# A change to a kernel

A Trainium2 kernel in Tile. Each change is traced through the code before it is run; then its result is given, and at the end why.

## The inputs

From the reference program:

~~~python
D_MODEL = 1024
BATCH = 1
SEQ = 256
DEPTH = 2
N_MIXERS = 2
GRID_W = 64
Q_BLOCK = 128
EPS = 1e-6
A_HEAD_DIM = 64
A_N_HEADS = D_MODEL // (2 * A_HEAD_DIM)
A_ROT = A_HEAD_DIM // 4
ROPE_THETA_1D = 500000.0
B_HEAD_DIM = 128
B_N_HEADS = D_MODEL // B_HEAD_DIM
B_N_KV = max(1, B_N_HEADS // 4)
B_GROUP = B_N_HEADS // B_N_KV
ROPE_THETA_AXIAL = 10000.0
D_FF = -(-8 * D_MODEL // (3 * 256)) * 256
N_A_LAYERS = (DEPTH + 1) // 2
N_B_LAYERS = DEPTH // 2
DEPTH_2 = 1
GMLP_WIDTH = 768
GMLP_GROUPS = 4
GMLP_GROUP_DIM = GMLP_WIDTH // GMLP_GROUPS
GMLP_CHUNK = 128
HEAD_DIM = 64
HEADS_PER_GROUP = 4
DILATED_GROUPS = ((128, 1), (512, 4), (2048, 16))
N_ATTN_GROUPS = 3
N_ATTN_HEADS = N_ATTN_GROUPS * HEADS_PER_GROUP
ATTN_WIDTH = N_ATTN_HEADS * HEAD_DIM
ATTN_OUT_WIDTH = HEADS_PER_GROUP * HEAD_DIM
ATTN_BLOCK = 128
ROPE_THETA = 500000.0
ROT_DIM = HEAD_DIM // 4
N_BRANCHES = 2
IN_WIDTH = 2 * GMLP_WIDTH + 3 * ATTN_WIDTH + N_BRANCHES * D_MODEL
D_FF_2 = 2816
def setup_inputs(seed=0):
    out = dict(first_inputs(seed))
    for name, value in second_inputs(seed + 1).items():
        if name != "x":
            out[name + "_2"] = value
    return out
def setup_inputs(seed=0):
    import zlib
    import numpy as np
    out = dict(_drawn_inputs(seed))
    spreads = {}
    factors = {'ada_b': 2.785,
     'norm1_g': 8.0,
     'norm2_g': 5.829,
     'a_lam_q1': 3.585,
     'a_lam_k1': 8.0,
     'a_lam_q2': 8.0,
     'a_subln_g': 8.0,
     'b_qnorm_g': 8.0,
     'b_knorm_g': 8.0,
     'mix_norm_g_2': 4.736,
     'gmlp_norm_g_2': 8.0,
     'ffn_norm_g_2': 10.926,
     'conv_b_2': 31.464,
     'final_norm_g_2': 8.064}
    for name, (base, spread) in spreads.items():
        noise = np.random.default_rng([zlib.crc32(name.encode()), seed]).standard_normal(out[name].shape)
        drawn = base * np.exp(spread * noise) if base else spread * noise
        out[name] = __import__('jax').numpy.asarray(drawn.astype(out[name].dtype))
    for name, factor in factors.items():
        out[name] = (out[name] * factor).astype(out[name].dtype)
    return out
~~~

## The kernel

This version passes the check below. Parts that the changes do not touch are left out, as marked.

~~~python
import math
from contextlib import ExitStack
import numpy as np
import concourse.bass as bass
import concourse.tile as tile
from concourse import mybir
from concourse._compat import with_exitstack
F32 = mybir.dt.float32
F32R = mybir.dt.float32r
I32 = mybir.dt.int32
AF = mybir.ActivationFunctionType
ALU = mybir.AluOpType
AX = mybir.AxisListType
PSUM = bass.MemoryType.PSUM
S = 256
UN = 1024
RB = 10
LIFT = 0
TM = 2
D = 1024
KC = 8
FC = 22
EPS = 1e-6
PI_LO = float(np.nextafter(np.float32(math.pi), np.float32(0)))
NEG = -1e30
COLS = {}
_n = 0
for _name, _w in (
    ("adab0", 48), ("adab1", 48), ("n1g0", 8), ("n1g1", 8), ("n2g0", 8), ("n2g1", 8),
    ("fing", 8), ("mixg", 8), ("ffng", 8), ("fin2g", 8), ("subg", 1), ("bs", 4),
    ("cw0", 22), ("cw1", 22), ("cw2", 22), ("cb", 22),
):
    COLS[_name] = (_n, _w)
    _n += _w
NCOL = _n
ROWS = {}
_n = 0
for _name, _w in (("lam", 256), ("qng", 128), ("kng", 128)):
    ROWS[_name] = (_n, _w)
    _n += _w
NROW = _n
CONS = {}
# ... lines 43 to 46 left out
NCON = _n
class Stream:
    def __init__(self, nc, units, raw_p, hi_p, lo_p, rb, ahead):
        self.nc, self.units = nc, units
        self.raw_p, self.hi_p, self.lo_p = raw_p, hi_p, lo_p
        self.rb, self.ahead = rb, ahead
        self.ndma = 0
        self.nconv = 0
        self.raw, self.hi, self.lo = {}, {}, {}
        self.cur = -1
    def dma(self, upto):
        while self.ndma <= min(upto, len(self.units) - 1):
            j = self.ndma
            ap = self.units[j]
            n = ap.shape[1]
            t = self.raw_p.tile([128, UN], F32, tag="raw", name="raw")
            self.last_dma = self.nc.sync.dma_start(out=t[:, :n], in_=ap)
            self.raw[j] = t
            self.ndma += 1
    def conv(self, upto, prefetch=True):
        while self.nconv <= min(upto, len(self.units) - 1):
# ... lines 68 to 70 left out
            hi = self.hi[j] = self.hi_p.tile([128, UN], F32R, tag="hi", name="hi")
            lo = self.lo[j] = self.lo_p.tile([128, UN], F32R, tag="lo", name="lo")
            raw = self.raw.pop(j)
            self.nc.scalar.copy(hi[:, :n], raw[:, :n])
            self.last_lo = self.nc.vector.tensor_tensor(lo[:, :n], raw[:, :n], hi[:, :n].bitcast(F32), op=ALU.subtract)
            self.nconv += 1
            if prefetch:
                self.dma(j + self.rb)
    def next_raw(self):
        self.cur += 1
        self.nconv += 1
        return self.raw.pop(self.cur)
    def next(self, prefetch=True):
        self.cur += 1
        self.conv(self.cur + (self.ahead if prefetch else 0), prefetch)
        return self.hi.pop(self.cur), self.lo.pop(self.cur)
class Lane:
    def __init__(self, tc, width, lift=0):
        self.tc, self.width, self.lift = tc, width, lift
        self.wait, self.act, self.done = [], [], set()
    def step(self, gen):
        with self.tc.high_priority(offset=min(self.lift, self.tc.cur_priority)) if self.lift else ExitStack():
            next(gen)
    def add(self, gen, deps=(), front=False):
        key = object()
        self.wait.insert(0 if front else len(self.wait), (key, gen, deps))
        return key
    def tick(self):
        for item in list(self.act):
            try:
                self.step(item[1])
            except StopIteration:
                self.act.remove(item)
                self.done.add(item[0])
        if len(self.act) < self.width:
            for item in self.wait:
                if all(d in self.done for d in item[2]):
                    self.wait.remove(item)
                    try:
                        self.step(item[1])
                        self.act.append(item[:2])
                    except StopIteration:
                        self.done.add(item[0])
                    break
    def busy(self):
        return bool(self.wait or self.act)
    def finish(self, keys):
        while not all(k in self.done for k in keys):
            self.tick()
@with_exitstack
def fused_blocks_kernel(ctx, tc, A, out):
    nc = tc.nc
    V, SC, T, G = nc.vector, nc.scalar, nc.tensor, nc.gpsimd
    uid = iter(range(1000))
    def pool(name, bufs=1, **kw):
        return ctx.enter_context(tc.tile_pool(name=name, bufs=bufs, **kw))
    cst = pool("cst")
    per = pool("per")
    raw_p = pool("rawp", RB)
    hi_p = pool("hip", 4)
    lo_p = pool("lop", 4)
    nrm = pool("nrm", 1)
    sq_p = pool("sqp", 3)
    mm_p = pool("mmp", 4, space=PSUM)
    at_p = pool("atp", 4, space=PSUM)
    class Phase:
        def __init__(self):
            self.st = ExitStack()
            self.pools = {}
        def __enter__(self):
            return self
        def __exit__(self, *a):
            return self.st.__exit__(*a)
        def tile(self, shape, dt, tag, bufs=1):
            if tag not in self.pools:
                self.pools[tag] = self.st.enter_context(tc.tile_pool(name=f"ph_{tag}_{next(uid)}", bufs=bufs))
            return self.pools[tag].tile(shape, dt, tag=tag, name=tag)
    def mmb():
        return mm_p.tile([128, 512], F32, tag="mm", name="mm")
    def atb():
        return at_p.tile([128, 512], F32, tag="at", name="at")
    def f32(ap):
        return ap.bitcast(F32)
    units = []
    def add_units(name, part=None):
        ap = A[name]
        for i in part or range(ap.shape[0]):
            if ap.shape[2] <= UN:
                units.append(ap[i])
                continue
            o = 0
            for k in (8, 7, 7):
                units.append(ap[i, :, o:o + k * 128])
                o += k * 128
    add_units("qkv0a")
    add_units("qkv0b")
    add_units("wo0")
    add_units("fin0")
    add_units("fout0")
    add_units("qkv1")
    add_units("wo1")
# ... lines 172 to 182 left out
    W = Stream(nc, units, raw_p, hi_p, lo_p, RB, 3)
    cb = cst.tile([128, D], F32, name="cb")
    nc.sync.dma_start(out=cb, in_=A["c"].broadcast_to([128, D]))
    cols = cst.tile([128, NCOL], F32, name="cols")
    SC.dma_start(out=cols, in_=A["cols"])
    x = per.tile([128, KC, S], F32, name="x")
    for i in range(0, KC, 4):
        nc.sync.dma_start(out=x[:, i:i + 4], in_=A["x"][:, i:i + 4])
    pos = cst.tile([128, 2], I32, name="pos")
    cons = cst.tile([128, NCON], F32, name="cons")
    rows = cst.tile([128, NROW], F32, name="rows")
    def late_inputs():
        nc.sync.dma_start(out=cons, in_=A["cons"])
        nc.sync.dma_start(out=rows, in_=A["rows"].broadcast_to([128, NROW]))
        nc.sync.dma_start(out=pos, in_=A["pos"])
    def col(name, i=0, n=None):
        o, w = COLS[name]
        return cols[:, o + i:o + (w if n is None else i + n)]
    def row(name):
        o, w = ROWS[name]
        return rows[:, o:o + w]
    def con(name):
        o, w = CONS[name]
        return cons[:, o:o + w]
    ident = con("ident")
    onesD = cst.tile([128, 128], F32, name="onesD")
    V.memset(onesD, 1.0 / D)
    ones128 = cst.tile([128, 128], F32, name="ones128")
    V.memset(ones128, 1.0 / 128)
    epsc = cst.tile([128, 1], F32, name="epsc")
    V.memset(epsc, EPS)
    hepsc = cst.tile([128, 1], F32, name="hepsc")
    V.memset(hepsc, -0.5 * EPS)
    mod = [cst.tile([128, 48], F32, name=f"mod{i}") for i in range(2)]
    ada_raw = {}
    early = ctx.enter_context(ExitStack())
    ada_p = early.enter_context(tc.tile_pool(name="adap", bufs=4))
    def ada_dma(l, u):
        t = ada_p.tile([128, D], F32, tag="ada", name="ada")
        with tc.issue_after(W.last_dma.ins) if W.ndma else ExitStack():
            nc.sync.dma_start(out=t, in_=A[f"ada{l}"][u])
        ada_raw[l, u] = t
    def ada_dot(l, u):
        w = ada_raw.pop((l, u))
        with tc.issue_after(W.last_lo.ins) if hasattr(W, "last_lo") else ExitStack():
            V.tensor_tensor_reduce(
                out=w, in0=w, in1=cb, scale=1.0, scalar=0.0, op0=ALU.mult, op1=ALU.add,
                accum_out=mod[l][:, u:u + 1],
            )
    adab = [col("adab0"), col("adab1")]
    modv = [cst.tile([128, 48], F32, name=f"modv{i}") for i in range(2)]
    def pair(t, base):
        return t[:, base:base + 16].rearrange("p (k two) -> p k two", two=2)
    def mod_shift_scale(l, base, g, k0, n):
        m, b, v = pair(mod[l], base), pair(adab[l], base), pair(modv[l], base)
        ks = slice(k0, k0 + n)
        V.tensor_tensor(v[:, ks, :], m[:, ks, :], b[:, ks, :], op=ALU.add)
        V.scalar_tensor_tensor(v[:, ks, 1], v[:, ks, 1], 1.0, g[:, ks], op0=ALU.add, op1=ALU.mult)
    def mod_gate(l, base, n=8):
        V.tensor_tensor(modv[l][:, base:base + n], mod[l][:, base:base + n], adab[l][:, base:base + n], op=ALU.add)
    def scale_col(l, base, k):
        return modv[l][:, base + 2 * k + 1:base + 2 * k + 2]
    def shift_col(l, base, k):
        return modv[l][:, base + 2 * k:base + 2 * k + 1]
    def gate_col(l, base, c):
        return modv[l][:, base + c:base + c + 1]
    tab = {"load": None, "used": []}
    def table(name):
        with ExitStack() as st:
            for i in tab["used"]:
                st.enter_context(tc.issue_after(i))
            tab["load"] = SC.preload_act_table_set(name).ins
        tab["used"] = [tab["load"]]
    def lut(*a, **k):
        with tc.issue_after(tab["load"]):
            i = SC.activation(*a, **k)
        tab["used"].append(i.ins)
        return i
    LNEXP, SILU, GELU, EXPTANH = "natural_log_exp_and_others", "silu_and_others", "gelu_and_others", "exp_and_others"
    def mm3(o, sh, sl, mh, ml, start, stop):
        T.matmul(o, lhsT=sh, rhs=mh, start=start, stop=False)
        T.matmul(o, lhsT=sh, rhs=ml, start=False, stop=False)
        T.matmul(o, lhsT=sl, rhs=mh, start=False, stop=stop)
    def rsqrt_refine(y, neg_half_a, tmp, out_y):
        V.tensor_tensor(tmp, y, y, op=ALU.mult)
        V.tensor_tensor(tmp, tmp, neg_half_a, op=ALU.mult)
        V.scalar_tensor_tensor(out_y, tmp, 1.5, y, op0=ALU.add, op1=ALU.mult)
    hh = per.tile([128, KC, S], F32R, name="hh")
    hl = per.tile([128, KC, S], F32R, name="hl")
    xa = per.tile([128, KC, S], F32, name="xa")
    nst = {}
    def norm_chunk(c, sq_scale_col=None):
        xc = x[:, c, :]
        if c == 0:
            nst["acc"] = nrm.tile([128, S], F32, tag="acc", name="acc")
            SC.activation(nst["acc"], xc, AF.Square)
        else:
            sq = sq_p.tile([128, S], F32, tag="sq", name="sq")
            SC.activation(sq, xc, AF.Square)
            if c < KC - 1:
                V.tensor_tensor(nst["acc"], nst["acc"], sq, op=ALU.add)
            else:
                nst["sq"] = sq
    def rstd_from(ss):
        y = nrm.tile([128, S], F32, tag="rs_y", name="rs_y")
        a = nrm.tile([128, S], F32, tag="rs_a", name="rs_a")
        tmp = nrm.tile([128, S], F32, tag="rs_t", name="rs_t")
        o = nrm.tile([128, S], F32, tag="rs_o", name="rs_o")
        lut(y, ss, AF.Ln, bias=epsc)
        lut(y, y, AF.Exp, scale=-0.5)
        V.tensor_scalar(a, ss, -0.5, -0.5 * EPS, op0=ALU.mult, op1=ALU.add)
        rsqrt_refine(y, a, tmp, o)
        return o
    def sum_sq():
        ss = atb()[:, :S]
        T.matmul(ss, lhsT=onesD, rhs=nst["acc"], start=True, stop=False)
        T.matmul(ss, lhsT=onesD, rhs=nst["sq"], start=False, stop=True)
        return ss
    def split_h(c, shift):
        t = xa[:, c, :]
        if shift is None:
            SC.copy(hh[:, c, :], t)
            V.tensor_tensor(hl[:, c, :], t, f32(hh[:, c, :]), op=ALU.subtract)
        else:
            SC.activation(hh[:, c, :], t, AF.Identity, bias=shift)
            V.scalar_tensor_tensor(
                hl[:, c, :], t, shift, f32(hh[:, c, :]), op0=ALU.add, op1=ALU.subtract
            )
    def update_x(c, ps, gate, a_col):
        if gate is None:
            V.tensor_tensor(x[:, c, :], ps, x[:, c, :], op=ALU.add)
        else:
            V.scalar_tensor_tensor(x[:, c, :], ps, gate, x[:, c, :], op0=ALU.mult, op1=ALU.add)
        norm_chunk(c)
        if a_col is not None:
            SC.activation(xa[:, c, :], x[:, c, :], AF.Copy, scale=a_col)
    def finish_norm(shift):
        r = rstd_from(sum_sq())
        for c in range(KC):
            V.tensor_tensor(xa[:, c, :], xa[:, c, :], r, op=ALU.mult)
            split_h(c, None if shift is None else shift(c))
    att = Lane(tc, 4, LIFT)
    ada = Lane(tc, 1)
    rate = [1.0, 0.0]
    def tick():
        att.tick()
        rate[1] += rate[0]
        while rate[1] >= 1.0:
            rate[1] -= 1.0
            ada.tick()
    need = {}
    def ada_job(l, us, after):
        def g():
            for i, u in enumerate(us):
                for v in us[i:i + 4]:
                    if (l, v) not in ada_raw:
                        ada_dma(l, v)
                ada_dot(l, u)
                yield
            after()
        return g()
    def evac_rope(ph, bank, cc, ss_):
        tm = ph.tile([128, 2, 4, 64], F32, "tm", TM)
        b = bank.rearrange("p (t n e) -> p t n e", t=2, n=4)
        SC.copy(tm[:, :, :, 16:], b[:, :, :, 16:])
        ra = ph.tile([128, 2, 4, 16], F32, "ra")
        rb = ph.tile([128, 2, 4, 16], F32, "rb")
# ... lines 350 to 360 left out
    def split_bank(bank, n, hi, lo):
        SC.copy(hi, bank[:, :n])
        V.tensor_tensor(lo, bank[:, :n], f32(hi), op=ALU.subtract)
    def trans2(ph, tm, tag, bufs=2):
        bk = atb()
        for j in range(2):
            for t in range(2):
                T.transpose(bk[:, j * 256 + t * 128:j * 256 + t * 128 + 128], tm[:, t, j * 128:(j + 1) * 128], ident)
        hi = ph.tile([128, 512], F32R, tag + "h", bufs)
        lo = ph.tile([128, 512], F32R, tag + "l", bufs)
        split_bank(bk, 512, hi, lo)
        return hi.rearrange("p (j q) -> p j q", j=2), lo.rearrange("p (j q) -> p j q", j=2)
    def trans2f(ph, tm, tag, bufs=2):
        bk = atb()
        for j in range(2):
            for t in range(2):
                T.transpose(bk[:, j * 256 + t * 128:j * 256 + t * 128 + 128], tm[:, t, j * 128:(j + 1) * 128], ident)
        o = ph.tile([128, 2, 256], F32, tag, bufs)
        SC.copy(o.rearrange("p j q -> p (j q)"), bk)
        return o
    def trans_wf(ph, p):
        bk = atb()
        for kt in range(2):
            for qt in range(2):
                T.transpose(bk[:, kt * 256 + qt * 128:kt * 256 + qt * 128 + 128], p[:, qt, kt * 128:kt * 128 + 128], ident)
        o = ph.tile([128, 2, 256], F32, "wT", 2)
        SC.copy(o.rearrange("p j q -> p (j q)"), bk)
        return o
    ropea_c = con("ropea")[:, 0:32].rearrange("p (t e) -> p t e", t=2)
    ropea_s = con("ropea")[:, 32:64].rearrange("p (t e) -> p t e", t=2)
    def proj_tok(bank):
        for u in range(2):
            wh, wl = W.next()
            w_h = wh.rearrange("p (k n) -> p k n", k=4)
            w_l = wl.rearrange("p (k n) -> p k n", k=4)
            for t in range(2):
                ts_ = slice(t * 128, t * 128 + 128)
                for k in range(4):
                    kk = 4 * u + k
                    mm3(bank[:, t * 256:t * 256 + 256], hh[:, kk, ts_], hl[:, kk, ts_], w_h[:, k], w_l[:, k],
                        kk == 0 and t == 0, kk == KC - 1 and t == 1)
            tick()
    def proj_feat(o, wh, wl, k0, kn, mh, ml, first, last):
        for k in range(kn):
            ks = slice(k * 128, k * 128 + 128)
            mm3(o, wh[:, ks], wl[:, ks], mh[:, k0 + k], ml[:, k0 + k], first and k == 0, last and k == kn - 1)
    def trans_w(ph, ws):
        bk = atb()
        for kt in range(2):
            for qt in range(2):
                T.transpose(bk[:, kt * 256 + qt * 128:kt * 256 + qt * 128 + 128], ws[qt][:, kt * 128:kt * 128 + 128], ident)
        hi = ph.tile([128, 512], F32R, "wTh", 2)
        lo = ph.tile([128, 512], F32R, "wTl", 2)
        split_bank(bk, 512, hi, lo)
        return hi.rearrange("p (j q) -> p j q", j=2), lo.rearrange("p (j q) -> p j q", j=2)
    def avmm(o, wT, vs, es):
        (wh_, wl_), (vh, vl) = wT, vs
        for kt in range(2):
            T.matmul(o, lhsT=vh[:, kt, es], rhs=wh_[:, kt], start=kt == 0, stop=False)
            T.matmul(o, lhsT=vh[:, kt, es], rhs=wl_[:, kt], start=False, stop=False)
            T.matmul(o, lhsT=vl[:, kt, es], rhs=wh_[:, kt], start=False, stop=kt == 1)
    def out_proj(oh, ol, hk, preps, l, gbase, abase):
        acc = None
        held = []
        for h in range(8):
            if acc is None:
                att.finish(preps)
                acc = [mmb() for _ in range(4)]
            att.finish([hk[h]])
            wh, wl = W.next()
            if h < 6:
                for c in range(KC):
                    cs = slice(c * 128, c * 128 + 128)
                    mm3(acc[c // 2][:, (c % 2) * 256:(c % 2) * 256 + 256], wh[:, cs], wl[:, cs], oh[:, h], ol[:, h], h == 0 and c % 2 == 0, False)
                tick()
            else:
                held.append((wh, wl))
        ada.finish([need[f"g1{l}"], need[f"s2{l}"]])
        rate[0] = 0.72
        for b in range(4):
            for c in (2 * b, 2 * b + 1):
                cs = slice(c * 128, c * 128 + 128)
                for j in range(2):
                    wh, wl = held[j]
                    mm3(acc[b][:, (c % 2) * 256:(c % 2) * 256 + 256], wh[:, cs], wl[:, cs], oh[:, 6 + j], ol[:, 6 + j], False, j == 1 and c % 2 == 1)
            for c in (2 * b, 2 * b + 1):
                update_x(c, acc[b][:, (c % 2) * 256:(c % 2) * 256 + 256], gate_col(l, gbase, c), scale_col(l, abase, c))
        tick()
    def ffn_in():
        b = mmb()
        for u in range(2):
            wh, wl = W.next()
            w_h = wh.rearrange("p (k s n) -> p k s n", k=4, s=2)
            w_l = wl.rearrange("p (k s n) -> p k s n", k=4, s=2)
            for k in range(4):
                kk = 4 * u + k
                for s in range(2):
                    mm3(b[:, s * 256:s * 256 + 256], w_h[:, k, s], w_l[:, k, s], hh[:, kk], hl[:, kk], kk == 0 and s == 0, kk == KC - 1 and s == 1)
            if u == 0:
                tick()
        return b
    def ffn_out(ffh, ffl, upd):
        for c in range(KC):
            b = atb()[:, :S]
            f = 0
            for n in (8, 7, 7):
                wh, wl = W.next()
                proj_feat(b, wh, wl, f, n, ffh, ffl, f == 0, f + n == FC)
                f += n
                if f < FC:
                    tick()
            upd(c, b)
            tick()
    def swiglu(upd, needs):
        table(SILU)
        with Phase() as ph:
            ffh = ph.tile([128, FC, S], F32R, "ffh")
            ffl = ph.tile([128, FC, S], F32R, "ffl")
            for f in range(FC):
                b = ffn_in()
                sg = ph.tile([128, S], F32, "sg", 2)
                pr = ph.tile([128, S], F32, "pr", 2)
                lut(sg, b[:, :S], AF.Silu)
                V.tensor_tensor(pr, b[:, S:], sg, op=ALU.mult)
                SC.copy(ffh[:, f], pr)
                V.tensor_tensor(ffl[:, f], pr, f32(ffh[:, f]), op=ALU.subtract)
                tick()
            ada.finish([need[n] for n in needs])
            table(LNEXP)
            ffn_out(ffh, ffl, upd)
    cc2 = cst.tile([128, 2, 16], F32, name="cc2")
    ss2 = cst.tile([128, 2, 16], F32, name="ss2")
    def rope_tables():
        rp = cst.tile([128, 2, 16], F32, name="rp")
        rn = cst.tile([128, 2, 16], F32, name="rn")
        rh = cst.tile([128, 2, 16], F32R, name="rh")
        rl = cst.tile([128, 2, 16], F32, name="rl")
        rm = cst.tile([128, 2, 16], F32, name="rm")
        posf = cst.tile([128, 2], F32, name="posf")
# ... lines 500 to 513 left out
        for _ in range(2):
# ... lines 515 to 519 left out
            for pc in pieces:
                for r_ in (f32(rh), rl):
                    V.tensor_scalar(rm, r_, -pc, None, op0=ALU.mult)
                    V.tensor_tensor(rp, rp, rm, op=ALU.add)
                yield
        V.tensor_scalar(rp, rp, PI_LO, -PI_LO, op0=ALU.min, op1=ALU.max)
        V.tensor_scalar(rm, rp, -1.0, None, op0=ALU.mult)
        V.tensor_tensor(rm, rm, rp, op=ALU.max)
# ... lines 528 to 531 left out
    table(SILU)
    lut(cb, cb, AF.Silu)
    table(LNEXP)
    def start_dma(k):
        if k < KC:
            ada_dma(0, 2 * k)
            ada_dma(0, 2 * k + 1)
            W.dma(2 * k + 1)
    start_dma(0)
    start_dma(1)
    ss0 = atb()[:, :S]
    for k in range(KC):
        SC.activation(xa[:, k, :], x[:, k, :], AF.Square)
        T.matmul(ss0, lhsT=onesD, rhs=xa[:, k, :], start=k == 0, stop=k == KC - 1)
    r0 = rstd_from(ss0)
    for k in range(KC):
        V.tensor_tensor(xa[:, k, :], x[:, k, :], r0, op=ALU.mult)
    def layer0():
        ph = Phase()
        banks = [mmb() for _ in range(4)] + [atb() for _ in range(4)]
        for k in range(KC):
            ada_dot(0, 2 * k)
            ada_dot(0, 2 * k + 1)
            start_dma(k + 2)
            if k == 3:
                late_inputs()
            mod_shift_scale(0, 0, col("n1g0"), k, 1)
            sc, sh = scale_col(0, 0, k), shift_col(0, 0, k)
            V.tensor_scalar(xa[:, k, :], xa[:, k, :], sc, sh, op0=ALU.mult, op1=ALU.add)
            SC.copy(hh[:, k, :], xa[:, k, :])
            V.tensor_tensor(hl[:, k, :], xa[:, k, :], f32(hh[:, k, :]), op=ALU.subtract)
            for g in range(2):
                w = W.next_raw()
                for t in range(2):
                    ts_ = slice(t * 128, t * 128 + 128)
                    for j in range(4):
                        T.matmul(banks[4 * g + j][:, t * 256:t * 256 + 256], lhsT=xa[:, k, ts_],
                                 rhs=w[:, j * 256:j * 256 + 256], start=k == 0 and t == 0, stop=k == KC - 1 and t == 1)
        for u in range(16, 16 + RB):
            W.dma(u)
            if u % 2 == 0 and (u - 16) // 2 < 3:
                ada_dma(0, u // 2 + 8)
        lamt = cst.tile([128, 8], F32, name="lamt")
        lj = cst.tile([128, 64], F32, name="lj")
# ... lines 576 to 582 left out
        gsub = cst.tile([128, 1], F32, name="gsub")
        V.tensor_scalar(gsub, col("subg"), 1.0 - LAM0, None, op0=ALU.mult)
        lut(lamt[:, 2:4], lamt[:, 0:2], AF.Exp)
        V.tensor_tensor(lamt[:, 4:5], lamt[:, 3:4], lamt[:, 2:3], op=ALU.subtract)
        V.tensor_scalar(lamt[:, 5:6], lamt[:, 4:5], -LAM0, None, op0=ALU.add)
        neglam = lamt[:, 5:6]
        oh = ph.tile([128, 8, S], F32R, "oh")
        ol = ph.tile([128, 8, S], F32R, "ol")
        grp = {}
        vts = {}
        def prep_a(g, q, k):
            qt = evac_rope(ph, q, ropea_c, ropea_s)
            kt = evac_rope(ph, k, ropea_c, ropea_s)
            yield
            grp[g] = trans2f(ph, qt, "qT", 4), trans2f(ph, kt, "kT", 4)
        def prep_v(g, v):
            vts[g] = ph.tile([128, 2, 256], F32, "vt", 4)
            SC.copy(vts[g].rearrange("p t e -> p (t e)"), v)
        def head_a(h):
            g, j = divmod(h, 2)
            qT, kT = grp[g]
            bks = [atb(), atb()]
            for qt in range(2):
                qs = slice(qt * 128, qt * 128 + 128)
                for c in range(2):
                    rs_ = slice(64 * c, 64 * c + 64)
                    T.matmul(bks[c][:, qt * 256:qt * 256 + 256], lhsT=qT[rs_, j, qs], rhs=kT[rs_, j], start=qt == 0, stop=qt == 1)
            st = ph.tile([128, 24], F32, "st", 4)
            p = ph.tile([128, 4, 256], F32, "p", 3)
            for c in range(2):
                V.tensor_reduce(st[:, 2 * c:2 * c + 2], bks[c].rearrange("p (q k) -> p q k", q=2), axis=AX.X, op=ALU.max)
            V.tensor_scalar(st[:, 4:8], st[:, 0:4], -0.125, None, op0=ALU.mult)
            for c in range(2):
                for qt in range(2):
                    i = 2 * c + qt
                    lut(p[:, i], bks[c][:, qt * 256:qt * 256 + 256], AF.Exp, bias=st[:, 4 + i:5 + i], scale=0.125,
                        accum_out=st[:, 8 + i:9 + i])
            V.reciprocal(st[:, 12:16], st[:, 8:12])
            V.tensor_scalar(st[:, 14:16], st[:, 14:16], neglam, None, op0=ALU.mult)
            for qt in range(2):
                SC.activation(p[:, 2 + qt], p[:, 2 + qt], AF.Copy, scale=st[:, 14 + qt:15 + qt])
                V.scalar_tensor_tensor(p[:, qt], p[:, qt], st[:, 12 + qt:13 + qt], p[:, 2 + qt], op0=ALU.mult, op1=ALU.add)
            yield
            wT = trans_wf(ph, p)
            yield
            while g not in vts:
                yield
            vt = vts[g]
            av = atb()[:, :256].rearrange("p (t e) -> p t e", t=2)
            for qt in range(2):
                for kt in range(2):
                    T.matmul(av[:, qt], lhsT=wT[:, kt, qt * 128:qt * 128 + 128], rhs=vt[:, kt, j * 128:j * 128 + 128],
                             start=qt == 0 and kt == 0, stop=qt == 1 and kt == 1)
            ao = ph.tile([128, 2, 128], F32, "ao", 2)
            for qt in range(2):
                SC.activation(ao[:, qt], av[:, qt], AF.Square, accum_out=st[:, 16 + qt:17 + qt])
            V.tensor_scalar(st[:, 16:18], st[:, 16:18], 1.0 / 128, EPS, op0=ALU.mult, op1=ALU.add)
            lut(st[:, 18:20], st[:, 16:18], AF.Ln)
            lut(st[:, 18:20], st[:, 18:20], AF.Exp, scale=-0.5)
            V.tensor_scalar(st[:, 16:18], st[:, 16:18], -0.5, None, op0=ALU.mult)
            rsqrt_refine(st[:, 18:20], st[:, 16:18], st[:, 20:22], st[:, 22:24])
            for qt in range(2):
                SC.activation(ao[:, qt], av[:, qt], AF.Copy, scale=st[:, 22 + qt:23 + qt])
            yield
            bk = atb()[:, :S]
            for qt in range(2):
                T.transpose(bk[:, qt * 128:qt * 128 + 128], ao[:, qt], ident)
            SC.activation(oh[:, h, :], bk, AF.Copy, scale=gsub)
            V.scalar_tensor_tensor(ol[:, h, :], bk, gsub, f32(oh[:, h, :]), op0=ALU.mult, op1=ALU.subtract)
        gk = {}
        hk = {}
        last = ()
        for g in range(4):
            for _ in prep_a(g, banks[g], banks[4 + g]):
                pass
        for h in range(8):
            hk[h] = att.add(head_a(h))
        att.tick()
        need["g10"] = ada.add(ada_job(0, list(range(16, 24)), lambda: mod_gate(0, 16)))
        need["s20"] = ada.add(ada_job(0, list(range(24, 40)), lambda: mod_shift_scale(0, 24, col("n2g0"), 0, 8)))
        need["g20"] = ada.add(ada_job(0, list(range(40, 48)), lambda: mod_gate(0, 40)))
        need["s11"] = ada.add(ada_job(1, list(range(0, 16)), lambda: mod_shift_scale(1, 0, col("n1g1"), 0, 8)))
        need["g11"] = ada.add(ada_job(1, list(range(16, 24)), lambda: mod_gate(1, 16)))
        need["s21"] = ada.add(ada_job(1, list(range(24, 40)), lambda: mod_shift_scale(1, 24, col("n2g1"), 0, 8)))
        need["g21"] = ada.add(ada_job(1, list(range(40, 48)), lambda: mod_gate(1, 40)))
        rate[0] = 1.2
        for g in range(4):
            b = mmb()
            proj_tok(b)
            prep_v(g, b)
        with ph:
            out_proj(oh, ol, hk, [], 0, 16, 24)
    layer0()
    finish_norm(lambda c: shift_col(0, 24, c))
    swiglu(lambda c, b: update_x(c, b, gate_col(0, 40, c), scale_col(1, 0, c)), ("g20", "s11"))
    finish_norm(lambda c: shift_col(1, 0, c))
    rb_c = con("ropeb")[:, 0:256].rearrange("p (t r e) -> p t r e", t=2, r=2)
    rb_s = con("ropeb")[:, 256:512].rearrange("p (t r e) -> p t r e", t=2, r=2)
    def layer1(ph):
        def norm_rope(bank, g):
            b = bank.rearrange("p (t n e) -> p t n e", t=2, n=2)
            tm = ph.tile([128, 2, 2, 128], F32, "tm", 2)
            st = ph.tile([128, 16], F32, "st2", 3)
            sqj = ph.tile([128, 128], F32, "sqj")
            for t in range(2):
                for n in range(2):
                    i = 2 * t + n
                    SC.activation(sqj, b[:, t, n], AF.Square, accum_out=st[:, i:i + 1])
            V.tensor_scalar(st[:, 4:8], st[:, 0:4], 1.0 / 128, EPS, op0=ALU.mult, op1=ALU.add)
            lut(st[:, 8:12], st[:, 4:8], AF.Ln)
            lut(st[:, 8:12], st[:, 8:12], AF.Exp, scale=-0.5)
            V.tensor_scalar(st[:, 4:8], st[:, 4:8], -0.5, None, op0=ALU.mult)
# ... lines 695 to 699 left out
            ra = ph.tile([128, 2, 2, 64], F32, "ra")
            rb = ph.tile([128, 2, 2, 64], F32, "rb")
# ... lines 702 to 713 left out
        def prep_k(bank):
            kt = norm_rope(bank, row("kng"))
            yield
            kv["k"] = trans2(ph, kt, "k1", 1)
        def prep_v(bank):
            vh = ph.tile([128, 2, 256], F32R, "v1h")
            vl = ph.tile([128, 2, 256], F32R, "v1l")
            split_bank(bank, 512, vh.rearrange("p t e -> p (t e)"), vl.rearrange("p t e -> p (t e)"))
            kv["v"] = vh, vl
            yield
        def prep_q(g, bank):
            qt = norm_rope(bank, row("qng"))
            yield
            grp[g] = trans2(ph, qt, "qT", 4)
        BS = 128 ** -0.5
        oh1 = ph.tile([128, 8, S], F32R, "oh")
        ol1 = ph.tile([128, 8, S], F32R, "ol")
        def head_b(h):
            g, j = divmod(h, 2)
            qh, ql = grp[g]
            kh, kl = kv["k"]
            vh, vl = kv["v"]
            n = h // 4
            bk = atb()
            p = ph.tile([128, 2, 256], F32, "p", 3)
            st = ph.tile([128, 8], F32, "st", 4)
            for qt in range(2):
                qs = slice(qt * 128, qt * 128 + 128)
                mm3(bk[:, qt * 256:qt * 256 + 256], qh[:, j, qs], ql[:, j, qs], kh[:, n], kl[:, n], True, True)
            V.tensor_reduce(st[:, 0:2], bk.rearrange("p (c k) -> p c k", c=2), axis=AX.X, op=ALU.max)
            V.tensor_scalar(st[:, 2:4], st[:, 0:2], -BS, None, op0=ALU.mult)
            for qt in range(2):
                lut(
                    p[:, qt], bk[:, qt * 256:qt * 256 + 256], AF.Exp, bias=st[:, 2 + qt:3 + qt], scale=BS,
                    accum_out=st[:, 4 + qt:5 + qt],
                )
            V.reciprocal(st[:, 6:8], st[:, 4:6])
            for qt in range(2):
                V.tensor_scalar(p[:, qt], p[:, qt], st[:, 6 + qt:7 + qt], None, op0=ALU.mult)
            yield
            wT = trans_w(ph, [p[:, 0], p[:, 1]])
            yield
            av = atb()[:, :S]
            avmm(av, wT, (vh, vl), slice(n * 128, n * 128 + 128))
            SC.copy(oh1[:, h, :], av)
            V.tensor_tensor(ol1[:, h, :], av, f32(oh1[:, h, :]), op=ALU.subtract)
        hk = {}
        qk_ = []
        b = mmb()
        proj_tok(b)
        kk = [att.add(prep_k(b))]
        b = mmb()
        proj_tok(b)
        kk.append(att.add(prep_v(b)))
        for g in range(4):
            b = mmb()
            proj_tok(b)
            q = att.add(prep_q(g, b), front=True)
            qk_.append(q)
            for j in range(2):
                hk[2 * g + j] = att.add(head_b(2 * g + j), (q, *kk))
        out_proj(oh1, ol1, hk, qk_, 1, 16, 24)
    with Phase() as ph1:
# ... lines 777 to 779 left out
    gfm = cst.tile([128, 8], F32, name="gfm")
    V.tensor_tensor(gfm, col("fing"), col("mixg"), op=ALU.mult)
    def upd_final(c, b):
# ... lines 783 to 787 left out
        if c == 0:
            nst["acc2"] = nrm.tile([128, S], F32, tag="acc2", name="acc2")
            SC.activation(nst["acc2"], xc, AF.Square)
        else:
            sq = sq_p.tile([128, S], F32, tag="sq", name="sq")
            SC.activation(sq, xc, AF.Square)
            if c < KC - 1:
                V.tensor_tensor(nst["acc2"], nst["acc2"], sq, op=ALU.add)
            else:
                nst["sq2"] = sq
    swiglu(upd_final, ("g21",))
    while ada.busy():
        ada.tick()
    early.close()
    s1 = sum_sq()
    s2 = atb()[:, :S]
    T.matmul(s2, lhsT=onesD, rhs=nst["acc2"], start=True, stop=False)
    T.matmul(s2, lhsT=onesD, rhs=nst["sq2"], start=False, stop=True)
    r1 = rstd_from(s1)
    r1s = nrm.tile([128, S], F32, tag="r1s", name="r1s")
    V.tensor_copy(r1s, r1)
    m2 = nrm.tile([128, S], F32, tag="m2", name="m2")
# ... lines 810 to 819 left out
    yah = ph2.tile([128, 6, S], F32R, "yah")
    yal = ph2.tile([128, 6, S], F32R, "yal")
    v2h = ph2.tile([128, 2, 768], F32R, "v2h")
    v2l = ph2.tile([128, 2, 768], F32R, "v2l")
    ybh = ph2.tile([128, 2, S], F32R, "ybh")
    ybl = ph2.tile([128, 2, S], F32R, "ybl")
    with Phase() as ph:
        wsm = ph.tile([128, 4, 128], F32, "wsm")
        wsh = ph.tile([128, 4, 128], F32R, "wsh")
        wsl = ph.tile([128, 4, 128], F32R, "wsl")
        gmg = ph.tile([128, 768], F32, "gmg")
# ... lines 831 to 837 left out
        vz = ph.tile([128, 2, 768], F32, "vz")
        uz = ph.tile([128, 2, 768], F32, "uz")
        vnh = ph.tile([128, 2, 768], F32R, "vnh")
        vnl = ph.tile([128, 2, 768], F32R, "vnl")
        table(GELU)
        for i in range(6):
            b = mmb()
            proj_tok(b)
            dst = (vz if i < 3 else uz)[:, :, (i % 3) * 256:(i % 3) * 256 + 256]
            lut(dst, b.rearrange("p (t n) -> p t n", t=2), AF.Gelu)
        def spatial():
            st = ph.tile([128, 16], F32, "st2")
            sj = ph.tile([128, 768], F32, "sj")
# ... lines 851 to 859 left out
            for t in range(2):
                V.scalar_tensor_tensor(vz[:, t], vz[:, t], st[:, 8 + t:9 + t], gmg, op0=ALU.mult, op1=ALU.mult)
                SC.copy(vnh[:, t], vz[:, t])
                V.tensor_tensor(vnl[:, t], vz[:, t], f32(vnh[:, t]), op=ALU.subtract)
                yield
            for g in range(4):
                bk = atb()
                o = bk[:, :384].rearrange("p (t n) -> p t n", t=2)
                gs = slice(g * 192, g * 192 + 192)
                mm3(o, wsh[:, g], wsl[:, g], vnh[:, :, gs], vnl[:, :, gs], True, True)
                V.scalar_tensor_tensor(uz[:, :, gs], o, col("bs", g, 1), uz[:, :, gs], op0=ALU.add, op1=ALU.mult)
                if g % 2:
                    yield
            for j in range(3):
                bk = atb()
                for i in range(2):
                    for t in range(2):
# ... lines 877 to 880 left out
                if j < 2:
                    yield
        sp = att.add(spatial())
        for i in range(3):
            b = mmb()
            proj_tok(b)
            bs3 = b.rearrange("p (t n) -> p t n", t=2)
            vs = slice(i * 256, i * 256 + 256)
            SC.copy(v2h[:, :, vs], bs3)
            V.tensor_tensor(v2l[:, :, vs], bs3, f32(v2h[:, :, vs]), op=ALU.subtract)
        att.finish([sp])
    def attention2(ph):
        qk2 = {}
        masks = ph.tile([128, 1152], F32, "masks")
        G.dma_start(out=masks, in_=A["masks"])
        mask0, mask1 = masks[:, 0:384], masks[:, 384:1152]
        def prep_c(p, g, bank):
            tm = evac_rope(ph, bank, cc2, ss2)
            yield
            bk = atb()
            for j in range(2):
                for t in range(2):
                    T.transpose(bk[:, j * 256 + t * 128:j * 256 + t * 128 + 128], tm[:, t, j * 128:(j + 1) * 128], ident)
            hi = ph.tile([128, 512], F32R, f"c{g}h")
            lo = ph.tile([128, 512], F32R, f"c{g}l")
            split_bank(bk, 512, hi, lo)
            qk2[p, g] = hi.rearrange("p (j q) -> p j q", j=2), lo.rearrange("p (j q) -> p j q", j=2)
        def slot_c(s):
            p, j = divmod(s, 2)
            rs_ = slice(64 * j, 64 * j + 64)
            st = ph.tile([128, 16], F32, "st2", 2)
            e0 = ph.tile([128, 384], F32, "e0")
            e1 = ph.tile([128, 768], F32, "e1")
            b0 = atb()
            for g in range(3):
                hi, lo = qk2[p, g]
                mm3(b0[:, g * 128:g * 128 + 256], hi[rs_, 0, 0:128], lo[rs_, 0, 0:128], hi[rs_, 1], lo[rs_, 1], True, True)
            V.tensor_tensor_reduce(out=e0, in0=b0[:, :384], in1=mask0, scale=1.0, scalar=-3e38, op0=ALU.add, op1=ALU.max,
                                   accum_out=st[:, 0:1])
            b1 = atb()
            b2 = atb()
            for g in range(3):
                hi, lo = qk2[p, g]
                o = b1[:, g * 256:g * 256 + 256] if g < 2 else b2[:, :256]
                mm3(o, hi[rs_, 0, 128:256], lo[rs_, 0, 128:256], hi[rs_, 1], lo[rs_, 1], True, True)
            V.tensor_tensor_reduce(out=e1[:, :512], in0=b1, in1=mask1[:, :512], scale=1.0, scalar=-3e38, op0=ALU.add,
                                   op1=ALU.max, accum_out=st[:, 1:2])
            V.tensor_tensor_reduce(out=e1[:, 512:], in0=b2[:, :256], in1=mask1[:, 512:], scale=1.0, scalar=-3e38,
                                   op0=ALU.add, op1=ALU.max, accum_out=st[:, 2:3])
            V.tensor_tensor(st[:, 1:2], st[:, 1:2], st[:, 2:3], op=ALU.max)
            V.tensor_scalar(st[:, 2:4], st[:, 0:2], -0.125, None, op0=ALU.mult)
            lut(e0, e0, AF.Exp, bias=st[:, 2:3], scale=0.125, accum_out=st[:, 4:5])
            lut(e1, e1, AF.Exp, bias=st[:, 3:4], scale=0.125, accum_out=st[:, 5:6])
            V.reciprocal(st[:, 6:8], st[:, 4:6])
            V.tensor_scalar(e0, e0, st[:, 6:7], None, op0=ALU.mult)
            V.tensor_scalar(e1, e1, st[:, 7:8], None, op0=ALU.mult)
            yield
            for g in range(3):
                hi = ph.tile([128, 2, S], F32R, "wzh", 2)
                lo = ph.tile([128, 2, S], F32R, "wzl", 2)
                G.memset(f32(hi[:, 1, 0:128]), 0.0)
                G.memset(f32(lo[:, 1, 0:128]), 0.0)
                bk = atb()
                T.transpose(bk[:, 0:128], e0[:, g * 128:g * 128 + 128], ident)
                T.transpose(bk[:, 128:256], e1[:, g * 256:g * 256 + 128], ident)
                T.transpose(bk[:, 256:384], e1[:, g * 256 + 128:g * 256 + 256], ident)
                if g == 2:
                    att.done.add(("slot", s))
                SC.copy(hi[:, 0, :], bk[:, 0:256])
                SC.copy(hi[:, 1, 128:], bk[:, 256:384])
                V.tensor_tensor(lo[:, 0, :], bk[:, 0:256], f32(hi[:, 0, :]), op=ALU.subtract)
                V.tensor_tensor(lo[:, 1, 128:], bk[:, 256:384], f32(hi[:, 1, 128:]), op=ALU.subtract)
                yield
                if g == 0:
                    av = atb()[:64, :S]
                hd = g * 4 + s
                vs = slice(hd * 64, hd * 64 + 64)
                for kt in range(2):
                    a, z = g == 0 and kt == 0, g == 2 and kt == 1
                    T.matmul(av, lhsT=v2h[:, kt, vs], rhs=hi[:, kt], start=a, stop=False)
                    T.matmul(av, lhsT=v2h[:, kt, vs], rhs=lo[:, kt], start=False, stop=False)
                    T.matmul(av, lhsT=v2l[:, kt, vs], rhs=hi[:, kt], start=False, stop=z)
            SC.copy(ybh[rs_, p, :], av)
            V.tensor_tensor(ybl[rs_, p, :], av, f32(ybh[rs_, p, :]), op=ALU.subtract)
        att.done.add(("slot", -1))
        gts = ph.tile([128, 16, S], F32, "gts")
        prev = ()
        for p in range(2):
            kk = []
            for g in range(3):
                b = mmb()
                proj_tok(b)
                kk.append(att.add(prep_c(p, g, b), prev, front=True))
            prev = tuple(att.add(slot_c(s), (*kk, ("slot", s - 1))) for s in (2 * p, 2 * p + 1))
            for u in range(4 * p, 4 * p + 4):
                b = mmb()
                for s in range(2):
                    wh, wl = W.next()
                    proj_feat(b[:, s * 256:s * 256 + 256], wh, wl, 0, 8, hh, hl, True, True)
                    tick()
                lut(gts[:, 2 * u:2 * u + 2].rearrange("p a b -> p (a b)"), b, AF.Tanh, scale=0.5)
        while att.busy():
            att.tick()
        for c in range(KC):
            wh, wl = W.next()
            b = mmb()
            proj_feat(b[:, :256], wh, wl, 0, 6, yah, yal, True, True)
            proj_feat(b[:, 256:], wh[:, 768:], wl[:, 768:], 0, 2, ybh, ybl, True, True)
            mab = ph.tile([128, 2, S], F32, "tm", 2)
# ... lines 990 to 1000 left out
    for c in range(KC):
        wh, wl = W.next()
        b = atb()[:, :S]
        proj_feat(b, wh, wl, 0, 8, hh, hl, True, True)
        update_x(c, b, None, col("ffng", c, 1))
        tick()
    finish_norm(None)
    with Phase() as ph:
        ffh = ph.tile([128, FC, S], F32R, "ffh")
        ffl = ph.tile([128, FC, S], F32R, "ffl")
        table(GELU)
        for f in range(FC):
            b = ffn_in()
            cv = ph.tile([128, S], F32, "sg", 2)
            pr = ph.tile([128, S], F32, "pr", 2)
# ... lines 1016 to 1030 left out
def _layout(i):
# ... lines 1032 to 1071 left out
    def kcols(w, starts):
        v = w.reshape(2, 4, 128, -1)
        u = np.stack([v[:, :, :, s:s + 256].transpose(0, 2, 1, 3) for s in starts])
        return f(u.reshape(2 * len(starts), 128, 1024))
    qkv = f(i["a_w_qkv"])[0]
    o["qkv0a"] = f(qkv.reshape(8, 128, 3, D)[:, :, :2].transpose(0, 2, 1, 3).reshape(16, 128, D))
# ... lines 1078 to 1081 left out
    def gate_up(w):
        v = w.reshape(2, 4, 128, 2, FC, 128)
        return f(v.transpose(4, 0, 2, 1, 3, 5).reshape(2 * FC, 128, 1024))
    def chunks(w):
        k = w.shape[0] // 128
        return f(w.reshape(k, 128, 8, 128).transpose(2, 1, 0, 3).reshape(8, 128, k * 128))
# ... lines 1088 to 1106 left out
def _masks():
    q, k = np.arange(S)[:, None], np.arange(S)[None, :]
    dist = q - k
    m = []
    for window, dil in ((128, 1), (512, 4), (2048, 16)):
        ok = (dist >= 0) & (dist % dil == 0) & (dist // dil <= window // dil)
        m.append(np.where(ok, 0.0, NEG))
    m0 = np.concatenate([a[:128, :128] for a in m], axis=1)
    m1 = np.concatenate([a[128:] for a in m], axis=1)
    return np.ascontiguousarray(np.concatenate([m0, m1], axis=1).astype(np.float32))
def _consts():
# ... lines 1118 to 1120 left out
    def angles(pos, half, theta):
        fr = np.float32(theta) ** (-np.arange(half, dtype=np.float32) / np.float32(half))
        a = (pos[:, None] * fr[None, :].astype(np.float32)).astype(np.float32).astype(np.float64)
        co, si = np.cos(a), np.sin(a)
        return np.concatenate([co, co], 1), np.concatenate([-si, si], 1)
# ... lines 1126 to 1129 left out
    cr, sr = angles(rpos, 32, 10000.0)
    cc, sc = angles(cpos, 32, 10000.0)
    c["ropeb"] = np.concatenate([tok(np.concatenate([cr, cc], 1)), tok(np.concatenate([sr, sc], 1))], axis=1)
    fr = np.float32(500000.0) ** (-np.arange(0, 16, 2, dtype=np.float32) / np.float32(16))
    c["ifreq"] = np.broadcast_to(fr[None, :], (128, 8))
    return np.ascontiguousarray(np.concatenate([c[n] for n in CONS], axis=1).astype(np.float32))
def kernel(**inputs):
# ... lines 1137 to 1141 left out
    aps = {
        n: nc.dram_tensor(f"in_{n}", a.shape, mybir.dt.from_np(a.dtype), kind="ExternalInput").ap()
        for n, a in arrays.items()
    }
    o = nc.dram_tensor("out_0", (128, KC, S), F32, kind="ExternalOutput").ap()
# ... lines 1147 to 1152 left out
~~~

## The check

Each version is built for the chip and then run in the instruction-level simulator with its race detector on. The run must end, and the outputs must be finite and agree with the reference within bounds. A version can fail by a data race, a semaphore race, a deadlock, NaN or inf, wrong values, a read of memory that it has not written, or a refusal by the build. The simulator fills memory that was never written with NaN and refuses most reads of bytes that still belong to an earlier tile. Tile gives a tile its slot at its first write; tiles of one tag take their slots in the order in which the code first writes them, while other ready work may be reordered; a deadlock over slots is found when the kernel is built.

## Change 1, to the kernel above

~~~diff
--- before.py
+++ after.py
@@ -17,6 +17,8 @@
 RB = 10
 LIFT = 0
 TM = 2
+LAG = (2, 1, 1)
+PACE0 = 0.6
 D = 1024
 KC = 8
 FC = 22
@@ -87,6 +89,7 @@
 class Lane:
     def __init__(self, tc, width, lift=0):
         self.tc, self.width, self.lift = tc, width, lift
+        self.pace, self.credit = 1.0, 0.0
         self.wait, self.act, self.done = [], [], set()
     def step(self, gen):
         with self.tc.high_priority(offset=min(self.lift, self.tc.cur_priority)) if self.lift else ExitStack():
@@ -102,16 +105,20 @@
             except StopIteration:
                 self.act.remove(item)
                 self.done.add(item[0])
-        if len(self.act) < self.width:
+        self.credit = min(self.credit + self.pace, 1.0 + self.pace)
+        while self.credit >= 1.0 and len(self.act) < self.width:
             for item in self.wait:
                 if all(d in self.done for d in item[2]):
                     self.wait.remove(item)
+                    self.credit -= 1.0
                     try:
                         self.step(item[1])
                         self.act.append(item[:2])
                     except StopIteration:
                         self.done.add(item[0])
                     break
+            else:
+                break
     def busy(self):
         return bool(self.wait or self.act)
     def finish(self, keys):
@@ -132,7 +139,8 @@
     nrm = pool("nrm", 1)
     sq_p = pool("sqp", 3)
     mm_p = pool("mmp", 4, space=PSUM)
-    at_p = pool("atp", 4, space=PSUM)
+    at_p = pool("atp", 2, space=PSUM)
+    sc_p = pool("scp", 2, space=PSUM)
     class Phase:
         def __init__(self):
             self.st = ExitStack()
@@ -149,6 +157,8 @@
         return mm_p.tile([128, 512], F32, tag="mm", name="mm")
     def atb():
         return at_p.tile([128, 512], F32, tag="at", name="at")
+    def scb():
+        return sc_p.tile([128, 512], F32, tag="sc", name="sc")
     def f32(ap):
         return ap.bitcast(F32)
     units = []
@@ -548,7 +558,7 @@
         V.tensor_tensor(xa[:, k, :], x[:, k, :], r0, op=ALU.mult)
     def layer0():
         ph = Phase()
-        banks = [mmb() for _ in range(4)] + [atb() for _ in range(4)]
+        banks = [mmb() for _ in range(4)] + [scb(), scb(), atb(), atb()]
         for k in range(KC):
             ada_dot(0, 2 * k)
             ada_dot(0, 2 * k + 1)
@@ -601,7 +611,7 @@
         def head_a(h):
             g, j = divmod(h, 2)
             qT, kT = grp[g]
-            bks = [atb(), atb()]
+            bks = [scb(), scb()]
             for qt in range(2):
                 qs = slice(qt * 128, qt * 128 + 128)
                 for c in range(2):
@@ -622,9 +632,11 @@
             for qt in range(2):
                 SC.activation(p[:, 2 + qt], p[:, 2 + qt], AF.Copy, scale=st[:, 14 + qt:15 + qt])
                 V.scalar_tensor_tensor(p[:, qt], p[:, qt], st[:, 12 + qt:13 + qt], p[:, 2 + qt], op0=ALU.mult, op1=ALU.add)
-            yield
+            for _ in range(LAG[0]):
+                yield
             wT = trans_wf(ph, p)
-            yield
+            for _ in range(LAG[1]):
+                yield
             while g not in vts:
                 yield
             vt = vts[g]
@@ -643,7 +655,8 @@
             rsqrt_refine(st[:, 18:20], st[:, 16:18], st[:, 20:22], st[:, 22:24])
             for qt in range(2):
                 SC.activation(ao[:, qt], av[:, qt], AF.Copy, scale=st[:, 22 + qt:23 + qt])
-            yield
+            for _ in range(LAG[2]):
+                yield
             bk = atb()[:, :S]
             for qt in range(2):
                 T.transpose(bk[:, qt * 128:qt * 128 + 128], ao[:, qt], ident)
@@ -657,6 +670,8 @@
                 pass
         for h in range(8):
             hk[h] = att.add(head_a(h))
+        att.pace = PACE0
+        att.credit = 1.0
         att.tick()
         need["g10"] = ada.add(ada_job(0, list(range(16, 24)), lambda: mod_gate(0, 16)))
         need["s20"] = ada.add(ada_job(0, list(range(24, 40)), lambda: mod_shift_scale(0, 24, col("n2g0"), 0, 8)))
@@ -672,6 +687,7 @@
             prep_v(g, b)
         with ph:
             out_proj(oh, ol, hk, [], 0, 16, 24)
+        att.pace = 1.0
     layer0()
     finish_norm(lambda c: shift_col(0, 24, c))
     swiglu(lambda c, b: update_x(c, b, gate_col(0, 40, c), scale_col(1, 0, c)), ("g20", "s11"))
@@ -734,7 +750,7 @@
             kh, kl = kv["k"]
             vh, vl = kv["v"]
             n = h // 4
-            bk = atb()
+            bk = scb()
             p = ph.tile([128, 2, 256], F32, "p", 3)
             st = ph.tile([128, 8], F32, "st", 4)
             for qt in range(2):
@@ -911,14 +927,14 @@
             st = ph.tile([128, 16], F32, "st2", 2)
             e0 = ph.tile([128, 384], F32, "e0")
             e1 = ph.tile([128, 768], F32, "e1")
-            b0 = atb()
+            b0 = scb()
             for g in range(3):
                 hi, lo = qk2[p, g]
                 mm3(b0[:, g * 128:g * 128 + 256], hi[rs_, 0, 0:128], lo[rs_, 0, 0:128], hi[rs_, 1], lo[rs_, 1], True, True)
             V.tensor_tensor_reduce(out=e0, in0=b0[:, :384], in1=mask0, scale=1.0, scalar=-3e38, op0=ALU.add, op1=ALU.max,
                                    accum_out=st[:, 0:1])
-            b1 = atb()
-            b2 = atb()
+            b1 = scb()
+            b2 = scb()
             for g in range(3):
                 hi, lo = qk2[p, g]
                 o = b1[:, g * 256:g * 256 + 256] if g < 2 else b2[:, :256]
~~~

### Trace

1. Hunks in order.
 - Constants: `LAG = (2, 1, 1)` and `PACE0 = 0.6`. `TM = 2` is unchanged.
 - `Lane`: `pace` and `credit` are added, and `tick` may start several generators.
 - Pools: `at_p` goes from 4 to 2 banks, and `sc_p` with 2 banks is new, tag "sc".
 - `scb()` helper.
 - `layer0` banks: four `mmb()`, then `scb(), scb(), atb(), atb()`.
 - `head_a`: `bks` come from `scb()`, and the yields become LAG loops.
 - Pace and credit are set before the first `att.tick()`, and pace is reset after `out_proj`.
 - `head_b`: `bk` comes from `scb()`.
 - `slot_c`: `b0`, `b1`, `b2` come from `scb()`.

2. PSUM space. Each tile is [128, 512] fp32, which is 2048 bytes or one bank. The pools ask for 4 + 2 + 2 = 8 banks, and the Trainium skill gives 8 banks of 2 KiB per partition. The total fits exactly, as 4 + 4 did before.

3. `Lane.tick`. With pace 0.6, credit is capped at 1.6, so at most one start occurs per tick. With pace 1.0, credit is capped at 2.0, so two starts are possible after idle ticks. The `for ... else: break` leaves the loop when no item is eligible, and each start subtracts 1.0, so the Python loop ends. `finish` keeps calling `tick`, and credit grows by at least 0.6 each time, so waiting heads do start. The `ada` lane has width 1 and cannot hold two active jobs. Nothing here stops host-side tracing.

4. `layer0` banks by index. `banks[0..3]` are mm, `banks[4]` and `banks[5]` are sc, and `banks[6]` and `banks[7]` are at. The matmuls write `banks[4 * g + j]` with `w[:, j * 256:...]`. For g = 0, j = 0..3 these are the q banks, and for g = 1 they are the k banks 4..7. All eight stay live until evacuated. The preceding `ss0 = atb()[:, :S]` is consumed by `rstd_from(ss0)`, so its slot can free before these matmuls. After the k loop, both at slots hold `banks[6]` and `banks[7]`.

5. Who empties `banks[6]` and `banks[7]`? The code runs `for g in range(4): for _ in prep_a(g, banks[g], banks[4 + g]): pass`. So `prep_a(2)` evacuates `banks[6]` and `prep_a(3)` evacuates `banks[7]`. Each evacuation is `evac_rope`, whose printed head is `tm = ph.tile([128, 2, 4, 64], F32, "tm", TM)` followed by `SC.copy(tm[:, :, :, 16:], b[:, :, :, 16:])`. The bank is read into a new tm tile. The rest of `evac_rope` is left out, but this copy alone is an accessor of the bank, so the bank cannot be released before it.

6. tm tiles in code order:
 - `prep_a(0)`: tm#0 (q from `banks[0]`), tm#1 (k from `banks[4]`)
 - `prep_a(1)`: tm#2, tm#3 (k from `banks[5]`)
 - `prep_a(2)`: tm#4, tm#5 (k from `banks[6]`)
 - `prep_a(3)`: tm#6, tm#7 (k from `banks[7]`)

 With `TM = 2` only two are alive at once. tm#0 and tm#1 get slots straight away.

7. What releases tm#0 and tm#1? `grp[g] = trans2f(ph, qt, "qT", 4), trans2f(ph, kt, "kT", 4)`. Each call does `bk = atb()`, then `T.transpose(bk[...], tm[:, t, ...], ident)`. The first transpose of tm#0 is the first write of a new at tile, so it needs a free at slot. Both are held by `banks[6]` and `banks[7]` (step 4).

8. Can the wait resolve by reordering? Suppose the scheduler lets other ready work go ahead.
 - To free `banks[6]`, the copy into tm#5 must run.
 - First writes within tag "tm" follow code order, so tm#2, tm#3 and tm#4 must come first.
 - tm#2 needs tm#0 or tm#1 released, and each needs its transposes into an at tile.
 - The at tile needs `banks[6]` or `banks[7]` released.

 The chain closes on itself: at slot → evacuation of `banks[6]` → tm slot → transposes of tm#0/tm#1 → at slot. No priority choice breaks it, since every edge is a slot or data dependency or the code order of first writes within tag "tm".

9. Does the same argument wrongly condemn the passing version? There all four k banks were at tiles: `banks[4..7]` on four slots. tm#1 = k of g = 0 empties `banks[4]`, freeing one at slot before any transpose. `trans2f` of q takes that slot, `SC.copy(o..., bk)` into "qT" (4 buffers) frees it, and k's `trans2f` reuses it. tm#0 and tm#1 then free, and g = 1 proceeds likewise. Slots come from a free pool, so one circulating bank suffices. After the change the first two k evacuations free sc banks, and `trans2f` cannot use those, since `atb()` draws only from `at_p`. The difference is exactly the moved allocation, so the model is consistent with the passing run.

10. Could the returned `qt` be something other than the tm tile, so that tm frees early? The return of `evac_rope` is among the left-out lines. `tm` is allocated with the shape that `trans2f` transposes after flattening, and the only other printed tiles, `ra` and `rb`, are [128, 2, 4, 16], too small for `tm[:, t, j * 128:(j + 1) * 128]`. The copied columns 16.. of each head exist only in tm. So the transposes read tm.

11. Remaining places. `head_a` takes two sc tiles, read by `tensor_reduce` and the Exp calls before the first yield, so heads chain through two slots. Its "p" has 3 buffers with a first lag of 2 ticks. At one start per tick or fewer, transposes follow in head order, giving no inversion.

12. `head_b` uses one sc bank, read in the same stage. `slot_c` takes b0, b1, b2 with two slots; b0 is drained by its `tensor_tensor_reduce` into `e0`, so b2 takes b0's slot. Its `av` is held in at across yields while later g transposes need another at slot: av uses one and bk the other. The gate `("slot", s - 1)` opens after the last transposes of slot s - 1, and its av is finished by matmuls that need no new at bank. These close without a finding.

13. Weighing. Steps 4 to 8 give a cycle certain on every schedule, met in layer 0 before any head runs. No race, unwritten read or space refusal precedes it. The forecast is a deadlock over the at and tm slots, reported when the kernel is built.

Verdict before the run: it deadlocks (chance of passing: 4 in 100).

### Result

The version deadlocked.

~~~text
DeadlockException: Deadlock detected!
Tile tm_500 (needed by I-501, InstTensorCopy from kernel.py::357) is waiting for a slot of tag 'tm' (without tag= or offset=, a tile's tag is its name) of pool 'ph_tm_2' (bufs=2); all of that tag's slots are held by tm_458, tm_472.
Tile at_480 (needed by I-481, InstMatmult from kernel.py::387) is waiting for a slot of tag 'at' (without tag= or offset=, a tile's tag is its name) of pool 'atp' (bufs=2); all of that tag's slots are held by at_175, at_176.
Tile hi_1206 (needed by I-1208, InstTensorCopy from kernel.py::76) is waiting for a slot of tag 'hi' (without tag= or offset=, a tile's tag is its name) of pool 'hip' (bufs=4); all of that tag's slots are held by hi_1024, hi_1077, hi_1156, hi_944.
Tile raw_1210 (needed by I-1211, InstDMACopy from kernel.py::65) is waiting for a slot of tag 'raw' (without tag= or offset=, a tile's tag is its name) of pool 'rawp' (bufs=10); all of that tag's slots are held by raw_1028, raw_1081, raw_1160, raw_634, raw_640, raw_694, raw_743, raw_824, raw_903, raw_948.
If the tiles on a line above must be live at the same time, raise bufs= for their tag or give some of them another tag.
  line 1163, in kernel: with _tile.TileContext(nc) as tc:
~~~

## Trying a fix

Steps 4 to 8 found this fault: at_175 and at_176 are `banks[6]` and `banks[7]`, tm_458 and tm_472 the first two tm tiles, at_480 the first transpose output. The hi and raw lines are knock-on waits. A repair must give the earliest evacuated k banks to tag "at".

~~~diff
--- before.py
+++ after.py
@@ -559,5 +559,5 @@
     def layer0():
         ph = Phase()
-        banks = [mmb() for _ in range(4)] + [scb(), scb(), atb(), atb()]
+        banks = [mmb() for _ in range(4)] + [atb(), atb(), scb(), scb()]
         for k in range(KC):
             ada_dot(0, 2 * k)
~~~

`prep_a(0)` now empties `banks[4]`, an at slot, before its transposes, and that slot serves them while `banks[5]` waits for `prep_a(1)`. The sc banks are emptied before the first head asks for `scb()`. PSUM stays at 8 banks. By the printed ticks, heads find their v tiles in time, so "wT" with 2 buffers does not block. Left-out users of `atb()` beside `s1` and `s2` remain the main risk, a small one. Chance of passing: 86 in 100.

The patched version passed the check.

The pass confirms that the new bank order breaks the cycle and that no second fault shows in the simulator; the patched version was not run on a chip. The patch cures the fault for the check and keeps the pool split, lags and pace. It gives up sc banks freed at groups 0 and 1. "A repair must give the earliest evacuated k banks" is too strong: step 9 has "one circulating bank suffices", and evacuating group 2 first is another, untested, place.

## Why change 1 failed

The deciding rule is that a tag draws only on its own `bufs`, and that its tiles are first written in code order. The second half comes from the stated check; the message shows the first. Before the change all four k banks were at tiles, so group 0's k evacuation freed a slot for its own transposes.

On a chip. The build stops while the instructions are being ordered, so no program exists and nothing reaches a chip.

The trace in hindsight. The forecast was right. Steps 4 to 8 decided it, and they hold. Step 10 inferred the return of `evac_rope`, which is among the left-out lines; the message supports it, since the tm slots are still held while the at tile waits. The doubts closed in steps 11 and 12, on `head_a`, `head_b` and `slot_c` over two sc and two at slots, are settled for the build and simulator by the patched version, which keeps those lines.

To carry over. When a pool, in PSUM or SBUF, is split or its buffers are cut, list which tiles hold the slots of a tag at each request that finds none free, and check that the last use of at least one of them does not itself need a slot, of any tag, that is released only through that request.
